# A change to a kernel

A Trainium2 kernel in raw Bass. Each change is traced through the code before it is run; then its result is given, and at the end why.

## The inputs

From the reference program:

~~~python
D_MODEL = 1024
BATCH = 1
SEQ = 512
DEPTH = 1
SSM_WIDTH = 512
SSM_GROUP = 16
SSM_GROUPS = SSM_WIDTH // SSM_GROUP
SSM_STATE = 64
DT_MIN = 0.001
DT_MAX = 0.1
N_HEADS = 8
N_KV_HEADS = 2
HEAD_DIM = 64
Q_PER_KV = N_HEADS // N_KV_HEADS
ATTN_WIDTH = N_HEADS * HEAD_DIM
KV_WIDTH = N_KV_HEADS * HEAD_DIM
WINDOW = 128
BLOCK = 128
SPLITS = (SSM_WIDTH,
          SSM_WIDTH + ATTN_WIDTH,
          SSM_WIDTH + ATTN_WIDTH + KV_WIDTH,
          SSM_WIDTH + ATTN_WIDTH + 2 * KV_WIDTH,
          SSM_WIDTH + ATTN_WIDTH + 2 * KV_WIDTH + D_MODEL)
IN_COLS = SSM_WIDTH + ATTN_WIDTH + 2 * KV_WIDTH + 2 * D_MODEL
N_GROUPS = 4
EXPERTS_PER_GROUP = 4
N_EXPERTS = N_GROUPS * EXPERTS_PER_GROUP
TOP_K = 2
D_EXPERT = 256
EPS = 1e-6
NEG = -1e30
kernel_name = "hybrid_s5_swa_sink_hmoe"
~~~

The reference program's inputs, by name, type and shape:

~~~text
x: float32 [1, 512, 1024]
norm_mix: float32 [1, 1024]
w_in: float32 [1, 1024, 3328]
ssm_lam_re: float32 [1, 32, 64]
ssm_lam_im: float32 [1, 32, 64]
ssm_log_dt: float32 [1, 32]
ssm_b_re: float32 [1, 32, 64, 16]
ssm_b_im: float32 [1, 32, 64, 16]
ssm_c_re: float32 [1, 32, 16, 64]
ssm_c_im: float32 [1, 32, 16, 64]
ssm_d: float32 [1, 512]
w_ssm_glu_val: float32 [1, 512, 1024]
w_ssm_glu_gate: float32 [1, 512, 1024]
q_norm: float32 [1, 64]
k_norm: float32 [1, 64]
attn_sinks: float32 [1, 8]
w_attn_up: float32 [1, 512, 1024]
w_out: float32 [1, 1024, 1024]
norm_ffn: float32 [1, 1024]
w_coarse: float32 [1, 1024, 4]
w_fine: float32 [1, 1024, 16]
w_expert_up: float32 [1, 16, 1024, 512]
w_expert_down: float32 [1, 16, 256, 1024]
~~~

## The kernel

This version passes the check below. Parts that the changes do not touch are left out, as marked.

~~~python
import math
from contextlib import ExitStack
import concourse.bass as bass
from concourse import mybir
F32 = mybir.dt.float32
F32R = mybir.dt.float32r
I32 = mybir.dt.int32
U32 = mybir.dt.uint32
ALU = mybir.AluOpType
ACT = mybir.ActivationFunctionType
AX_X = mybir.AxisListType.X
P = 128
# ... lines 13 to 19 left out
def hybrid_layer(nc, x, norm_mix, w_in, lam_re, lam_im, log_dt, b_re, b_im, c_re, c_im, d_skip,
                 w_glu_val, w_glu_gate, q_norm, k_norm, sinks, w_attn_up, w_out, norm_ffn,
                 w_coarse, w_fine, w_up, w_down, out):
    SEQ, D = x.shape[1], x.shape[2]
    DC = D // P
    TT = SEQ // P
    SSM_W = d_skip.shape[1]
    CT_ = SSM_W // P
    GROUPS, STATE = lam_re.shape[1], lam_re.shape[2]
    GCH = b_re.shape[3]
    ST = GROUPS * STATE // P
    SPC = ST // CT_
    SUB = 4
    CH = SEQ // SUB
    TCH = 2 * GCH
    HEADS, HD = sinks.shape[1], q_norm.shape[1]
    KVH = 2
    QPK = HEADS // KVH
    AW = HEADS * HD
    KW = KVH * HD
    NG = w_coarse.shape[2]
    NE = w_fine.shape[2]
    EPG = NE // NG
    DE = w_down.shape[2]
    UP_N = 2 * DE
    CAP = P
    MORE = SEQ // CAP - 1
    EARLY = 2
# ... lines 48 to 52 left out
    with ExitStack() as ctx:
        def sb(name, shape, dt=F32):
            return ctx.enter_context(nc.sbuf_tensor(name, shape, dt))
        def sem(name):
            return ctx.enter_context(nc.semaphore(name))
        SLOT = DC * 512
        DOWN = 2 * D
        SSM_FLOATS = 2 * 512 + 2 * 512 + 2 * SPC * (SUB + 1) * TCH + 512 + 2 * 512 + 2 * 512 + 2 * 512 + 6 * 512
        PIECE = DC * 256
        sizes = dict(raw=2 * PIECE, pair=4 * PIECE, ht=2 * SLOT, uz=CT_ * 512, qy=4 * 512, gs=SLOT, ga=SLOT, u4=ST * CH,
                     att=3 * 1024, v=TT * KW, kt=KVH * SEQ, ssm=max(SSM_FLOATS, 4 * DOWN))
# ... lines 64 to 66 left out
        arenas = [sb("arena_front", [P, n_front]), sb("arena_back", [P, sum(sizes.values()) - n_front])]
# ... lines 68 to 71 left out
        def part(name, start, size, /, **dims):
            o = at[name] + start
            v = arenas[0][:, o:o + size] if name in front else arenas[1][:, o - n_front:o - n_front + size]
            if dims:
                v = v.rearrange("row (%s) -> row %s" % (" ".join(dims), " ".join(dims)),
                                **{k: d for k, d in list(dims.items())[1:]})
            return v
# ... lines 79 to 95 stand in the diff
        uT = part("uz", 0, CT_ * 512, c=CT_, j=SUB, n=CH)
        zT = part("uz", 0, CT_ * 512, c=CT_, t=SEQ)
        qT = part("qy", 0, 4 * 512, h=4, t=SEQ)
        u4 = part("u4", 0, ST * CH, s=ST, n=CH)
# ... lines 100 to 106 left out
        def R(i):
            return part("att", i * P, P)[0:ST, :]
# ... lines 109 to 121 left out
        Ec, Es = spart("Ec", q=SPC, n=CH), spart("Es", q=SPC, n=CH)
        w1T = spart("w1T", f=2, q=SPC, n=P)
# ... lines 124 to 137 stand in the diff
        ones = sb("ones", [P, P])
        slot_no = sb("slot_no", [P, CAP])
        neg_dist = sb("neg_dist", [P, 2 * P])
        tok_id = sb("tok_id", [P, TT])
        e_no = sb("e_no", [P, NE])
        e_rev = sb("e_rev", [P, NE])
        par_i = sb("par_i", [P, 1], I32)
# ... lines 145 to 152 stand in the diff
        ssq = sb("ssq", [P, 2 * TT])
        rstd = sb("rstd", [P, 2 * TT])
# ... lines 155 to 157 left out
        prm = sb("prm", [P, 7, ST])
        b_raw = spart("Sre", 0, 512, f=2, s=ST, h=GCH)
        c_raw = spart("Sim", 0, 512, f=2, c=CT_, p=STATE)
        c_exp = part("ga", 0, 1024, f=2, c=CT_, g=2, p=STATE)
# ... lines 162 to 167 left out
        rw = sb("rw", [P, DC, NG + NE])
# ... lines 169 to 175 stand in the diff
        flag = sb("flag", [1, 1], I32)
        idx_all = sb("idx_all", [P, NE], U32)
        gate_all = sb("gate_all", [P, NE])
        idx = sb("idx", [P, 2], U32)
        gate = sb("gate", [P, 1])
# ... lines 181 to 183 left out
        pj = [bank("pj0"), bank("pj1")]
        tp = [bank("tp0"), bank("tp1")]
# ... lines 186 to 198 stand in the diff
        sq_done = sem("sq_done")
        var_done = sem("var_done")
        rstd_done = sem("rstd_done")
        xn_done = sem("xn_done")
        hT_done = sem("hT_done")
        pj_full, tp_full = sem("pj_full"), sem("tp_full")
        pj_free = [sem("pj_free0"), sem("pj_free1")]
        tp_free = [sem("tp_free0"), sem("tp_free1")]
# ... lines 207 to 212 left out
        prm_act, prm_dve = sem("prm_act"), sem("prm_dve")
        rows_done, prm_done, cexp_done, ct_done, bbd_done = (sem(n) for n in ("rows_done", "prm_done", "cexp_done", "ct_done", "bbd_done"))
# ... lines 215 to 219 left out
        z_sq, z_arg, z_th, z_done = (sem(n) for n in ("z_sq", "z_arg", "z_th", "z_done"))
        mg_full, mg_act, mg_free, merged_done = (sem(n) for n in ("mg_full", "mg_act", "mg_free", "merged_done"))
        x2_done = sem("x2_done")
        n2_done, h2T_done, lg_full = (sem(n) for n in ("n2_done", "h2T_done", "lg_full"))
# ... lines 224 to 227 left out
        pick_done, idx_full, idx_done = (sem(n) for n in ("pick_done", "idx_full", "idx_done"))
        gathered = [sem("gathered0"), sem("gathered1")]
        y_stored = [sem("y_stored0"), sem("y_stored1")]
        xt_full, xt_done, up_full, th_done, act_done = (sem(n) for n in ("xt_full", "xt_done", "up_full", "th_done", "act_done"))
        at_full, at_done, dn_full, y_scaled = (sem(n) for n in ("at_full", "at_done", "dn_full", "y_scaled"))
        o_pick, o_idxf, o_idx, o_gath, o_xt, o_xtd, o_up = (sem(n) for n in ("o_pick", "o_idxf", "o_idx", "o_gath", "o_xt", "o_xtd", "o_up"))
# ... lines 234 to 238 left out
        pj_order, tp_order = [], []
# ... lines 240 to 250 stand in the diff
        for i in range(2 * DC + 1):
# ... lines 252 to 261 left out
        n_pj, n_tp = len(pj_order), len(tp_order)
        def uses(order, key):
            n = order.index(key)
            return n, n % 2, n // 2
        KV0 = SSM_W + AW
        G0 = KV0 + 2 * KW
        pieces = [("in", 0), ("in", 256), ("in", KV0), ("in", SSM_W), ("in", SSM_W + 256)] + \
                 [("in", G0 + 256 * i) for i in range(DC)] + [("merge", P * m) for m in range(DC)] + \
# ... lines 270 to 277 stand in the diff
            if n < P_QKV:
                eng.wait_ge(pj_full, pj_order.index(("u", 2 * n + 1)) + 1)
            elif n < P_G:
                eng.wait_ge(pj_full, pj_order.index(("qkv", TT * (n - P_QKV + 1) - 1)) + 1)
            elif n < P_M:
                eng.wait_ge(pj_full, pj_order.index(("gate", 2 * (n - P_G) + 1)) + 1)
# ... lines 284 to 290 stand in the diff
            else:
                eng.wait_ge(low_done_v, on_dve.index(n) + 1)
        def piece_loads(n):
# ... lines 294 to 312 stand in the diff
            return part("att", (m % 2) * 1536, 1536, f=3, t=SEQ)
        def bc(v, shape):
            return v.broadcast_to(shape)
# ... lines 316 to 318 left out
        def _(sp):
            for t in range(TT):
                sp.dma_start(x_in[:, t, :], x[0, t * P:(t + 1) * P, :]).then_inc(x_loaded[t], 16)
            def load_piece(n):
                kind, c0 = pieces[n]
# ... lines 324 to 336 left out
            for f, m in enumerate((b_re, b_im)):
                v = m[0].rearrange("(s g) p h -> g p s h", g=2)
                for gl in range(2):
# ... lines 340 to 346 stand in the diff
                sp.dma_start(qg[h * HD:(h + 1) * HD, 1:2], k_norm[0].rearrange("(p o) -> p o", o=1)).then_inc(small_loaded, 16)
            sp.dma_start(sink[:], sinks[0:1, :].broadcast_to([P, HEADS])).then_inc(small_loaded, 16)
            sp.dma_start(rw[:, :, 0:NG], w_coarse[0].rearrange("(k p) n -> p k n", p=P)).then_inc(small_loaded, 16)
            sp.dma_start(rw[:, :, NG:NG + NE], w_fine[0].rearrange("(k p) n -> p k n", p=P)).then_inc(small_loaded, 16)
            load_piece(2)
            load_piece(3)
            sp.wait_ge(uT_done, CT_)
            for j in range(SUB):
                for q in range(SPC):
                    sp.dma_start(u4[j * TCH:(j + 1) * TCH, q::SPC, :],
                                 uT[q * TCH:(q + 1) * TCH, :, j, :]).then_inc(u4_loaded, 16)
# ... lines 358 to 378 stand in the diff
                    sp.dma_start(ring[r].rearrange("p (k n) -> p k n", k=DC),
# ... lines 380 to 402 left out
        def _(g):
            n_pool = [0]
            def link(ins):
                n_pool[0] += 1
                ins.then_inc(pool_chain, 1)
                g.wait_ge(pool_chain, n_pool[0])
# ... lines 409 to 411 left out
            g.affine_select(out=ident[:], in_=ident[:], compare_op=ALU.not_equal, fill=1.0, base=0,
                            pattern=[[-1, P]], channel_multiplier=1).then_inc(const_ready, 1)
            g.iota(par_i[:], pattern=[[0, 1]], base=0, channel_multiplier=1).then_inc(const_ready, 1)
            g.wait_ge(const_ready, 1)
            def inverse_root(dst, src, width, ready, n, done):
                g.wait_ge(ready, n)
# ... lines 418 to 423 stand in the diff
            g.iota(slot_no[:], pattern=[[1, CAP]], base=0, channel_multiplier=0,
                   allow_small_or_imprecise_dtypes=True).then_inc(const_ready, 1)
            g.iota(tok_id[:], pattern=[[P, TT]], base=0, channel_multiplier=1,
                   allow_small_or_imprecise_dtypes=True).then_inc(const_ready, 1)
# ... lines 428 to 520 left out
        def _(act):
# ... lines 522 to 547 stand in the diff
                act.activation(uT[:, c].rearrange("p j n -> p n j"), pj[b][:].rearrange("p (n j) -> p n j", j=SUB),
                               ACT.Copy).then_inc(pj_free[b], 1)
                act.wait_ge(pj_free[b], uses(pj_order, ("u", c))[2] + 1)
                act.sem_inc(uT_done, 1)
                if c == 2:
                    split_high(2)
            for j in range(3 * TT):
                n, b, _ = uses(pj_order, ("qkv", j))
# ... lines 556 to 644 left out
            for m in range(DC):
# ... lines 646 to 649 left out
                act.activation(merge_tmp(m)[:, 0, :], merge_banks(m)[0][:], ACT.Tanh, scale=0.25).then_inc(mg_act, 1)
                if m:
                    merged_high(m - 1)
            merged_high(DC - 1)
# ... lines 654 to 660 stand in the diff
                    act.dma_start(h2_rows[(t - 1) * P:t * P, :], xg[(t - 1) % 2]).then_inc(h2_stored[t - 1], 16)
            act.wait_ge(n2_done, TT)
            act.dma_start(h2_rows[(TT - 1) * P:, :], xg[(TT - 1) % 2]).then_inc(h2_stored[TT - 1], 16)
# ... lines 664 to 696 left out
            with act.If(over > 0):
                for b in range(2):
                    act.wait_ge(y_stored[b], 8 * NE)
                with act.Fori(0, MORE) as j:
                    with act.Fori(0, NE) as e:
# ... lines 702 to 706 left out
                        for h in range(2):
                            act.activation(y_out[0][:, h * 512:(h + 1) * 512], mb[h][:], ACT.Copy,
                                           scale=gate[:, 0:1]).then_inc(o_y, 1)
# ... lines 710 to 713 left out
        def _(v):
            n_dve = [0]
            def mark(ins):
                n_dve[0] += 1
                ins.then_inc(dve_chain, 1)
            def settle():
                v.wait_ge(dve_chain, n_dve[0])
            def link(ins):
                mark(ins)
                settle()
# ... lines 724 to 748 stand in the diff
            v.wait_ge(prm_act, 1)
            dt_bc = bc(ldt[:, 1, :].rearrange("s (g o) -> s g o", o=1), [ST, 2, STATE])
            g2 = lambda i: R(i).rearrange("s (g p) -> s g p", g=2)
            tt(g2(2), g2(0), dt_bc, ALU.mult).then_inc(prm_dve, 1)
# ... lines 753 to 755 left out
            link(stt(R(4), R(10), -TWO_PI_HIGH, R(3), ALU.mult, ALU.add))
            link(stt(R(4), R(10), -TWO_PI_LOW, R(4), ALU.mult, ALU.add))
# ... lines 758 to 797 stand in the diff
            settle()
            link(ts(R(17), R(13), 1.0, None, ALU.subtract))
# ... lines 800 to 805 left out
            mark(tt(R(20), R(20), R(21), ALU.subtract))
            settle()
# ... lines 808 to 815 stand in the diff
            for f in range(2):
# ... lines 817 to 820 left out
            n, b, used = uses(tp_order, ("prm",))
# ... lines 822 to 966 left out
            def scan_tile(c):
# ... lines 968 to 971 left out
                X, Y = (mb[i][:].rearrange("p (q n) -> p q n", q=SPC) for i in range(2))
# ... lines 973 to 1054 left out
            for m in range(DC):
# ... lines 1056 to 1063 left out
                v.sem_inc(mg_free, 1)
                link(stt(t3[:, 1, :], ts_gate[:, m, :], 1.0, t3[:, 1, :], ALU.add, ALU.mult))
                stt(t3[:, 1, :], t3[:, 1, :], 0.25, t3[:, 2, :], ALU.mult, ALU.add).then_inc(merged_done, 1)
                if m:
# ... lines 1068 to 1088 stand in the diff
            s_ = lambda i: rs_[:, i, :]
            col = lambda i: s_(i).rearrange("p (t o) -> p t o", o=1)
# ... lines 1091 to 1122 left out
            link(tt(s_(9), s_(8), s_(4), ALU.mult))
            link(tt(s_(10), s_(9), s_(6), ALU.mult))
# ... lines 1125 to 1132 stand in the diff
            link(ts(r(7), r(6), -float(4 * SEQ), float(4 * SEQ), ALU.mult, ALU.add))
            tt(pos[:].rearrange("p e t -> p t e"), r(10), r(7), ALU.add).then_inc(route_done, 1)
            v.wait_ge(route_done, 1)
            for e in range(NE):
                if e >= 2:
                    v.wait_ge(idx_full, e - 1)
                tt(pick[e % 2], bc(slot_no[:].rearrange("p (o n) -> p o n", o=1), [P, TT, CAP]),
                   bc(pos[:, e, :].rearrange("p (t o) -> p t o", o=1), [P, TT, CAP]), ALU.is_equal).then_inc(pick_done, 1)
                if e in (EARLY + 1, NE - 1):
# ... lines 1142 to 1150 stand in the diff
                link(tt(r(9), r(oh), r(10), ALU.mult))
                link(v.tensor_reduce(s_(12), r(9), AX_X, ALU.add))
# ... lines 1153 to 1156 left out
                link(v.tensor_copy(dest[:, k, :], s_(11)))
# ... lines 1158 to 1175 stand in the diff
                    rows_turned(1 - r_, i * 2 + (r_ + 2))
            swiglu(0, NE - 1)
# ... lines 1178 to 1180 left out
            with v.If(over > 0):
                for b in range(2):
                    v.wait_ge(y_stored[b], 8 * NE)
                with v.Fori(0, MORE) as j:
                    ts(pos[:], pos[:], float(-CAP), None, ALU.add).then_inc(o_pos, 1)
                    v.wait_ge(o_pos, j + 1)
                    v.sem_inc(gather_turn, 1)
                    with v.Fori(0, NE) as e:
                        tt(pick[0], bc(slot_no[:].rearrange("p (o n) -> p o n", o=1), [P, TT, CAP]),
                           bc(pos[:, bass.ds(e, 1), :].rearrange("p e (t o) -> p (e t) o", o=1), [P, TT, CAP]),
# ... lines 1191 to 1201 stand in the diff
                        stt(act_e[0], a1_e[0], 0.5, pj[0][:, DE:UP_N], ALU.mult, ALU.mult).then_inc(o_act, 1)
# ... lines 1203 to 1212 left out
        def _(pe):
            def fill(order, frees, key):
                n, b, used = uses(order, key)
                if used:
                    pe.wait_ge(frees[b], used)
                return b
# ... lines 1219 to 1232 left out
            def piece_ready(n):
                pe.wait_ge(high_done, n + 1)
# ... lines 1235 to 1241 stand in the diff
                w = piece_w(P_U + c // 2, k=DC, n=256)
                b = fill(pj_order, pj_free, ("u", c))
# ... lines 1244 to 1254 stand in the diff
                for k in range(2):
                    ins = pe.transpose(tp[b][:, k * P:(k + 1) * P],
                                       qk_nrm[j % 4][:, 2 * k:2 * k + 2, :].rearrange("p h d -> p (h d)"), ident[:])
                ins.then_inc(tp_full, 1)
            for j in range(3 * TT):
                if j % TT == 0:
                    piece_ready(P_QKV + j // TT)
                w = piece_w(P_QKV + j // TT, k=DC, n=256)
# ... lines 1263 to 1275 stand in the diff
                turn_qk(j)
# ... lines 1277 to 1395 left out
            def turn_norm2(t):
                pe.wait_ge(n2_done, t + 1)
                if t:
                    pe.wait_ge(h2T_done, 2 * t)
                else:
                    for b in range(2):
                        pe.wait_ge(tp_free[b], (n_tp + 1 - b) // 2)
                for f in range(2):
                    for k in range(4):
                        ins = pe.transpose(tp[f][:, k * P:(k + 1) * P], xg[t % 2][:, (4 * f + k) * P:(4 * f + k + 1) * P], ident[:])
                    ins.then_inc(tp_full, 1)
            def router(t):
                pe.wait_ge(h2T_done, 2 * (t + 1))
                for k in range(DC):
# ... lines 1410 to 1430 stand in the diff
            pe.matmul(sc[0][:, 0:TT * NE], before[:], flat(6), start=True, stop=False)
            pe.matmul(sc[0][:, 0:TT * NE], ones[:], flat(7), start=False, stop=True).then_inc(lg_full, 1)
            pe.matmul(mb[0][:, 0:NE], ones[:], cnt[:], start=True, stop=True).then_inc(lg_full, 1)
# ... lines 1434 to 1443 stand in the diff
                for f in range(2):
                    if not (isinstance(e, int) and e == 0):
                        pe.wait_ge(xt_done, e * 2 + (f - 1))
# ... lines 1447 to 1458 left out
            def turn_act(n4, e):
                e4 = (n4 + 3) % 4
# ... lines 1461 to 1500 left out
            with pe.If(over > 0):
                w = ring[0].rearrange("p (k n) -> p k n", k=DC)
                with pe.Fori(0, MORE) as j:
                    with pe.Fori(0, NE) as e:
# ... lines 1505 to 1511 stand in the diff
                        for k in range(DC):
                            ins = pe.transpose(tp[k // 4][:, (k % 4) * P:(k % 4 + 1) * P], xg[0][:, k * P:(k + 1) * P], ident[:])
                        ins.then_inc(o_xt, 1)
                        pe.wait_ge(o_xtd, (b + 1) * 2)
# ... lines 1516 to 1531 left out
_OUTS = [((1, 512, 1024), 'float32')]
# ... lines 1533 to 1548 left out
    got = tuple(r.results[0][f"out_{i}_dram"] for i in range(len(_OUTS)))
    return got[0]
~~~

## The check

Each version is built for the chip and then run in the instruction-level simulator with its race detector on. The run must end, and the outputs must be finite and agree with the reference within bounds. A version can fail by a data race, a semaphore race, a deadlock, NaN or inf, wrong values, a read of memory that it has not written, or a refusal by the build. The simulator fills memory that was never written with NaN and refuses most reads of bytes that still belong to an earlier tile. The race detector takes semaphore waits and drains, with what follows from them, as order. Queue order serves between TensorE's matmuls and transposes, except in the row-tile case below; on another engine it does not order a compute instruction's write after an earlier compute instruction's read, whatever the distance. It also counts as data races, when nothing orders them, two engines on one PSUM bank and 32-partition quadrant, reads included; two matmuls from different row tiles of one tiling mode into one bank and quadrant; and two Pool instructions in which different Q7 cores both read or both write the same 16 partitions, the cores being counted from each operand's start partition. A wait on an engine's compute instruction covers its earlier compute instructions. Most reads of SBUF or PSUM bytes last written under another tensor's name are refused, padding included.

## Change 1, to the kernel above

~~~diff
--- before.py
+++ after.py
@@ -79,17 +79,18 @@
         def rounded(name, where, start, shape):
             return nc.alloc_sbuf_tensor_at(name, shape, F32R, offset=arena_at + 4 * (at[where] + start))
         raw = [part("raw", s * PIECE, PIECE) for s in range(2)]
-        w_high = [rounded(f"w_high{s}", "pair", 2 * s * PIECE, [P, PIECE]) for s in range(2)]
-        w_low = [rounded(f"w_low{s}", "pair", (2 * s + 1) * PIECE, [P, PIECE]) for s in range(2)]
+        places = [("pair", 0), ("pair", 2 * PIECE), ("ht", 0), ("ht", 2 * PIECE)]
+        w_high = [rounded(f"w_high{s}", name, o, [P, PIECE]) for s, (name, o) in enumerate(places)]
+        w_low = [rounded(f"w_low{s}", name, o + PIECE, [P, PIECE]) for s, (name, o) in enumerate(places)]
         h_high = rounded("h_high", "ht", 0, [P, DC, SEQ])
         h_low = rounded("h_low", "ht", SLOT, [P, DC, SEQ])
         m_high = rounded("m_high", "gs", 0, [P, DC, SEQ])
         m_low = rounded("m_low", "ga", 0, [P, DC, SEQ])
-        ring = [part("raw", 0, SLOT), part("ht", 0, SLOT), part("pair", 0, SLOT), part("pair", SLOT, SLOT)]
         down = [part("ssm", s * DOWN, DOWN, k=2, n=D) for s in range(4)]
         x_in = part("gs", 0, SLOT, t=TT, d=D)
         xn = part("ga", 0, SLOT, t=TT, d=D)
-        h_tmp = [part("kt", 512 * i, 512, k=4, n=P) for i in range(2)]
+        mix_gain = part("qy", 0, D)
+        ffn_gain = part("kt", 0, D)
         x2 = part("uz", 0, SLOT, t=TT, d=D)
         ts_gate = part("gs", 0, SLOT, m=DC, t=SEQ)
         ta_gate = part("ga", 0, SLOT, m=DC, t=SEQ)
@@ -124,14 +125,14 @@
         w1 = spart("w1", f=2, q=SPC, i=SUB, c=TCH)
         tb = [spart(f"t{i}", q=SPC, n=CH) for i in range(4)]
         Sre, Sim = spart("Sre", q=SPC, n=CH), spart("Sim", q=SPC, n=CH)
-        xg = [part("ht", SLOT + D * i, D) for i in range(2)]
-        xgT = [part("ht", SLOT + 2 * D + D * i, D, k=DC, n=P) for i in range(2)]
+        xg = [part("raw", D * i, D) for i in range(2)]
+        xgT = [part("raw", 2 * D + D * i, D, k=DC, n=P) for i in range(2)]
         y_out = [part("gs", D * i, D) for i in range(2)]
         th_e = [part("gs", 2048 + 256 * i, 256) for i in range(2)]
         a1_e = [part("gs", 2560 + 256 * i, 256) for i in range(2)]
         act_e = [part("gs", 3072 + 256 * i, 256) for i in range(2)]
         actT = [part("gs", 3584 + 256 * i, 256, k=2, n=P) for i in range(2)]
-        pick = [part("u4", 512 * i, 512, t=TT, n=CAP) for i in range(2)]
+        pick = [rounded(f"pick{i}", "u4", 512 * i, [P, TT, CAP])[:] for i in range(2)]
         gath = [part("pair", D * i, D) for i in range(2 * TT)]
         ident = sb("ident", [P, P])
         before = sb("before", [P, P])
@@ -145,8 +146,6 @@
         par = sb("par", [P, 3])
         half_col = sb("half_col", [P, 16])
         halfpi = sb("halfpi", [P, 1])
-        g_mix = sb("g_mix", [P, DC])
-        g_ffn = sb("g_ffn", [P, DC])
         d_col = sb("d_col", [P, CT_])
         qg = sb("qg", [P, 3])
         sink = sb("sink", [P, HEADS])
@@ -169,7 +168,7 @@
         rt = part("att", 0, 12 * TT * NE, f=12, t=TT, e=NE)
         lg = part("att", 768, TT * (NG + NE), t=TT, n=NG + NE)
         rs_ = sb("rs_", [P, 16, TT])
-        tg = part("att", 1024, NE * TT * 2, e=NE, t=TT, n=2)
+        tg = rounded("tg", "att", 1024, [P, NE, TT, 4])
         pos = sb("pos", [P, NE, TT])
         cnt = sb("cnt", [P, NE])
         flag_f = sb("flag_f", [P, 1])
@@ -186,13 +185,14 @@
         sc = [bank("sc0"), bank("sc1")]
         mb = [bank("m0"), bank("m1")]
         const_ready = sem("const_ready")
-        small_loaded, rows_loaded, gain_loaded = sem("small_loaded"), sem("rows_loaded"), sem("gain_loaded")
+        small_loaded, rows_loaded = sem("small_loaded"), sem("rows_loaded")
+        mix_gain_loaded, ffn_gain_loaded = sem("mix_gain_loaded"), sem("ffn_gain_loaded")
         x_loaded = [sem(f"x_loaded{t}") for t in range(TT)]
         x_again = sem("x_again")
         ring_loaded = [sem(f"ring_loaded{s}") for s in range(4)]
         raw_loaded = [sem("raw_loaded0"), sem("raw_loaded1")]
         high_done, low_done_v, low_done_p = sem("high_done"), sem("low_done_v"), sem("low_done_p")
-        ht_tmp_done, h_high_done = sem("ht_tmp_done"), sem("h_high_done")
+        h_high_done = sem("h_high_done")
         zy_high, zy_low = sem("zy_high"), sem("zy_low")
         m_high_done, m_low_done = sem("m_high_done"), sem("m_low_done")
         down_loaded = [sem(f"down_loaded{s}") for s in range(4)]
@@ -240,11 +240,9 @@
         for t in range(TT):
             tp_order += [("h", t, f) for f in range(2)]
         pj_order += [("u", c) for c in range(CT_)]
-        tp_order += [("prm",)]
+        tp_order += [("prm",), ("ct", 0), ("ct", 1)]
         for j in range(3 * TT):
             pj_order += [("qkv", j)]
-            if j == 0:
-                tp_order += [("ct", 0), ("ct", 1)]
             if j >= 2:
                 tp_order += [("qkt", j - 2)]
         tp_order += [("qkt", j) for j in range(3 * TT - 2, 3 * TT)]
@@ -270,8 +268,12 @@
                  [("out", 256 * i) for i in range(D // 256)]
         NP = len(pieces)
         P_U, P_QKV, P_G, P_M, P_OUT = 0, 2, 5, 5 + DC, 5 + 2 * DC
-        on_pool = [n for n in range(NP) if P_G <= n < P_M]
+        NOUT = NP - P_OUT
+        on_pool = [n for n in range(NP) if n == 0 or P_G <= n < P_M]
         on_dve = [n for n in range(NP) if n not in on_pool]
+        def split_place(n):
+            return n % 2 if n < P_OUT + 2 else 2 + n % 2
+        ring = [part(name, o, SLOT) for name, o in (places[split_place(P_OUT + e)] for e in range(4))]
         def piece_size(n):
             return 3 * 512 if pieces[n][0] == "merge" else PIECE
         def piece_used(eng, n):
@@ -284,7 +286,7 @@
             elif n < P_OUT:
                 eng.wait_ge(mg_full, 3 * (n - P_M + 1))
             else:
-                eng.wait_ge(pj_full, n_pj + TT * (n - P_OUT + 1))
+                eng.wait_ge(pj_full, n_pj + NOUT * (TT - 1) + n - P_OUT + 1)
         def low_ready(eng, n):
             if n in on_pool:
                 eng.wait_ge(low_done_p, on_pool.index(n) + 1)
@@ -294,19 +296,22 @@
             return sum(16 * (3 if pieces[j][0] == "merge" else 1) for j in range(n % 2, n + 1, 2))
         def split_high(n):
             nc.scalar.wait_ge(raw_loaded[n % 2], piece_loads(n))
-            if n >= 2:
+            if n >= P_OUT + 2:
+                piece_used(nc.scalar, P_OUT - 1)
+            elif n >= 2:
                 piece_used(nc.scalar, n - 2)
             z = piece_size(n)
-            nc.scalar.activation(w_high[n % 2][:, 0:z], raw[n % 2][:, 0:z], ACT.Copy).then_inc(high_done, 1)
+            nc.scalar.activation(w_high[split_place(n)][:, 0:z], raw[n % 2][:, 0:z], ACT.Copy).then_inc(high_done, 1)
         def split_low(eng, n):
             eng.wait_ge(high_done, n + 1)
             z = piece_size(n)
-            eng.tensor_tensor(w_low[n % 2][:, 0:z], raw[n % 2][:, 0:z], w_high[n % 2][:, 0:z].bitcast(F32), ALU.subtract
+            s = split_place(n)
+            eng.tensor_tensor(w_low[s][:, 0:z], raw[n % 2][:, 0:z], w_high[s][:, 0:z].bitcast(F32), ALU.subtract
                               ).then_inc(low_done_p if n in on_pool else low_done_v, 1)
         def piece_w(n, /, **dims):
             z = piece_size(n)
             pat = "p (%s) -> p %s" % (" ".join(dims), " ".join(dims))
-            return [w[n % 2][:, 0:z].rearrange(pat, **dims) for w in (w_high, w_low)]
+            return [w[split_place(n)][:, 0:z].rearrange(pat, **dims) for w in (w_high, w_low)]
         def merge_banks(m):
             return [pj[0], sc[0], mb[0]] if m % 2 == 0 else [pj[1], sc[1], mb[1]]
         def merge_tmp(m):
@@ -340,7 +345,6 @@
                     sp.dma_start(b_raw[gl * STATE:(gl + 1) * STATE, f], v[gl]).then_inc(small_loaded, 16)
             for f, m in enumerate((c_re, c_im)):
                 sp.dma_start(c_raw[:, f], m[0].rearrange("(c g) h p -> (g h) c p", c=CT_)).then_inc(small_loaded, 16)
-            sp.dma_start(g_ffn[:], norm_ffn[0].rearrange("(k p) -> p k", p=P)).then_inc(small_loaded, 16)
             sp.dma_start(d_col[:], d_skip[0].rearrange("(k p) -> p k", p=P)).then_inc(small_loaded, 16)
             for h in range(2):
                 sp.dma_start(qg[h * HD:(h + 1) * HD, 0:1], q_norm[0].rearrange("(p o) -> p o", o=1)).then_inc(small_loaded, 16)
@@ -358,21 +362,15 @@
             for n in range(4, NP):
                 if n == P_OUT:
                     sp.wait_ge(zy_low, 2)
+                    sp.dma_start(ffn_gain, norm_ffn[0:1, :].broadcast_to([P, D])).then_inc(ffn_gain_loaded, 16)
                     sp.dma_start(x2[:, :, :], x[0].rearrange("(t p) d -> p t d", p=P)).then_inc(x_again, 16)
                 load_piece(n)
             for e in range(4):
-                if e == 0:
-                    for n in range(NP - 2, NP):
-                        low_ready(sp, n)
-                elif e == 1:
-                    piece_used(sp, P_OUT - 1)
-                else:
-                    piece_used(sp, max(n for n in range(NP) if n % 2 == e % 2))
+                sp.dma_start(down[e], w_down[0, e].rearrange("(k p) n -> p k n", p=P)).then_inc(down_loaded[e], 16)
+            for e in range(4):
+                piece_used(sp, P_OUT + e)
                 sp.dma_start(ring[e].rearrange("p (k n) -> p k n", k=DC),
                              w_up[0, e].rearrange("(k p) n -> p k n", p=P)).then_inc(ring_loaded[e], 16)
-                if e == 0:
-                    sp.wait_ge(z_done, CT_)
-                sp.dma_start(down[e], w_down[0, e].rearrange("(k p) n -> p k n", p=P)).then_inc(down_loaded[e], 16)
             with sp.Fori(0, NE // 4 - 1) as i:
                 for r in range(4):
                     sp.wait_ge(up_full, i * 4 + (r + 1))
@@ -418,6 +416,7 @@
                 g.tensor_tensor(dst, src, half_col[:, 0:width], ALU.pow).then_inc(done, 1)
             for t in range(TT):
                 inverse_root(rstd[:, t:t + 1], ssq[:, t:t + 1], 1, var_done, t + 1, rstd_done)
+            split_low(g, 0)
             link(g.memset(ones[:], 1.0))
             g.affine_select(out=before[:], in_=ones[:], compare_op=ALU.is_gt, fill=0.0, base=0,
                             pattern=[[1, P]], channel_multiplier=-1).then_inc(const_ready, 1)
@@ -522,26 +521,27 @@
             act.dma_start(R(0), lam_re[0].rearrange("(s g) p -> s (g p)", g=2)).then_inc(rows_loaded, 16)
             act.dma_start(R(1), lam_im[0].rearrange("(s g) p -> s (g p)", g=2)).then_inc(rows_loaded, 16)
             act.dma_start(ldt[:, 0, :], log_dt[0].rearrange("(s g) -> s g", g=2)).then_inc(rows_loaded, 16)
-            act.dma_start(g_mix[:], norm_mix[0].rearrange("(k p) -> p k", p=P)).then_inc(gain_loaded, 16)
+            act.dma_start(mix_gain, norm_mix[0:1, :].broadcast_to([P, D])).then_inc(mix_gain_loaded, 16)
             act.wait_ge(rows_loaded, 16 * 3)
             act.activation(ldt[:, 1, :], ldt[:, 0, :], ACT.Exp).then_inc(prm_act, 1)
             act.wait_ge(prm_dve, 1)
             act.activation(R(5), R(2), ACT.Exp).then_inc(prm_act, 1)
             act.activation(R(6), R(2), ACT.Exp, scale=float(SUB)).then_inc(prm_act, 1)
-            split_high(0)
             for t in range(TT):
                 act.wait_ge(x_loaded[t], 16)
                 act.activation(xn[:, t, :], x_in[:, t, :], ACT.Square, accum_out=ssq[:, t:t + 1]).then_inc(sq_done, 1)
-                if t == 0:
-                    act.wait_ge(prm_dve, 2)
-                    act.wait_ge(const_ready, 2)
-                    act.activation(R(7), R(4), ACT.Sin).then_inc(prm_act, 1)
-                    act.activation(R(8), R(9), ACT.Sin, scale=-1.0, bias=halfpi[0:ST, :]).then_inc(prm_act, 1)
-            split_high(1)
+            act.wait_ge(prm_dve, 2)
+            act.wait_ge(const_ready, 2)
+            act.activation(R(7), R(4), ACT.Sin).then_inc(prm_act, 1)
+            act.activation(R(8), R(9), ACT.Sin, scale=-1.0, bias=halfpi[0:ST, :]).then_inc(prm_act, 1)
             for n in range(2 * TT):
-                act.wait_ge(ht_tmp_done, n + 1)
                 t, f = n // 2, n % 2
-                act.activation(h_high[:, 4 * f:4 * f + 4, t * P:(t + 1) * P], h_tmp[f], ACT.Copy).then_inc(h_high_done, 1)
+                m, b, _ = uses(tp_order, ("h", t, f))
+                act.wait_ge(tp_full, m + 1)
+                act.activation(h_high[:, 4 * f:4 * f + 4, t * P:(t + 1) * P], tp[b][:].rearrange("p (k n) -> p k n", k=4),
+                               ACT.Copy).then_inc(h_high_done, 1)
+                if n in (TT - 1, 2 * TT - 1):
+                    split_high(n // TT)
             for c in range(CT_):
                 n, b, _ = uses(pj_order, ("u", c))
                 act.wait_ge(pj_full, n + 1)
@@ -654,7 +654,7 @@
             for n in range(P_OUT + 1, NP):
                 split_high(n)
             for t in range(TT):
-                act.wait_ge(x2_done, 3 * TT + t + 1)
+                act.wait_ge(x2_done, NOUT * (t + 1))
                 act.activation(part("att", t % 2 * D, D), x2[:, t, :], ACT.Square, accum_out=ssq[:, TT + t:TT + t + 1]).then_inc(sq_done, 1)
                 if t:
                     act.wait_ge(n2_done, t)
@@ -724,25 +724,26 @@
             tt, ts, stt = v.tensor_tensor, v.tensor_scalar, v.scalar_tensor_tensor
             def scale_tile(t):
                 v.wait_ge(rstd_done, t + 1)
-                ts(xn[:, t, :], x_in[:, t, :], rstd[:, t:t + 1], None, ALU.mult).then_inc(xn_done, 1)
+                stt(xn[:, t, :], x_in[:, t, :], rstd[:, t:t + 1], mix_gain, ALU.mult, ALU.mult).then_inc(xn_done, 1)
             def norm2(t):
                 v.wait_ge(sq_done, TT + t + 1)
                 mean_var(ssq[:, TT + t:TT + t + 1], D)
                 v.wait_ge(rstd_done, TT + t + 1)
                 if t == 0:
-                    v.wait_ge(mg_full, 3 * DC)
+                    v.wait_ge(ffn_gain_loaded, 16)
+                    for n in range(NP - 2, NP):
+                        low_ready(v, n)
                 if t >= 2:
                     v.wait_ge(h2_stored[t - 2], 16)
                     v.wait_ge(tp_full, n_tp + 2 * (t - 1))
-                ts(xg[t % 2], x2[:, t, :], rstd[:, TT + t:TT + t + 1], None, ALU.mult).then_inc(n2_done, 1)
+                stt(xg[t % 2], x2[:, t, :], rstd[:, TT + t:TT + t + 1], ffn_gain, ALU.mult, ALU.mult).then_inc(n2_done, 1)
             def norm2_turned(t):
                 if t >= 2:
                     v.wait_ge(lg_full, t - 1)
                 for f in range(2):
                     v.wait_ge(tp_full, n_tp + 2 * t + f + 1)
-                    tt(xgT[t % 2][:, 4 * f:4 * f + 4, :], tp[f][:].rearrange("p (k n) -> p k n", k=4), gain[f],
-                       ALU.mult).then_inc(h2T_done, 1)
-            gain = [bc(g_ffn[:, 4 * f:4 * f + 4].rearrange("p (k o) -> p k o", o=1), [P, 4, P]) for f in range(2)]
+                    v.tensor_copy(xgT[t % 2][:, 4 * f:4 * f + 4, :], tp[f][:].rearrange("p (k n) -> p k n", k=4)
+                                  ).then_inc(h2T_done, 1)
             def mean_var(dst, n):
                 ts(dst, dst, 1.0 / n, EPS, ALU.mult, ALU.add).then_inc(var_done, 1)
             v.wait_ge(rows_loaded, 16 * 3)
@@ -758,40 +759,27 @@
             link(ts(R(4), R(4), 3.1415925, -3.1415925, ALU.min, ALU.max))
             link(ts(R(9), R(4), -1.0, None, ALU.mult))
             tt(R(9), R(9), R(4), ALU.max).then_inc(prm_dve, 1)
-            for t in range(TT):
-                v.wait_ge(sq_done, t + 1)
-                mean_var(ssq[:, t:t + 1], D)
-                if t == 0:
-                    mark(tt(R(11), R(0), R(0), ALU.mult))
-                    link(tt(R(12), R(1), R(1), ALU.mult))
-                    link(tt(R(11), R(11), R(12), ALU.add))
-                    link(v.reciprocal(R(12), R(11)))
-                if t > 0:
-                    scale_tile(t - 1)
-            scale_tile(TT - 1)
-            v.wait_ge(gain_loaded, 16)
             def turned_low(n):
                 t, f = n // 2, n % 2
+                _, b, _ = uses(tp_order, ("h", t, f))
                 v.wait_ge(h_high_done, n + 1)
                 hs = (slice(None), slice(4 * f, 4 * f + 4), slice(t * P, (t + 1) * P))
-                tt(h_low[hs], h_tmp[f], h_high[hs].bitcast(F32), ALU.subtract).then_inc(hT_done, 1)
-            for n in range(2 * TT):
-                t, f = n // 2, n % 2
-                m, b, used = uses(tp_order, ("h", t, f))
-                if n >= 2:
-                    turned_low(n - 2)
-                    v.wait_ge(hT_done, n - 1)
-                v.wait_ge(tp_full, m + 1)
-                tt(h_tmp[f], tp[b][:].rearrange("p (k n) -> p k n", k=4),
-                   bc(g_mix[:, 4 * f:4 * f + 4].rearrange("p (k o) -> p k o", o=1), [P, 4, P]),
-                   ALU.mult).then_inc(tp_free[b], 1)
-                v.wait_ge(tp_free[b], used + 1)
-                v.sem_inc(ht_tmp_done, 1)
-                if n == 1:
-                    split_low(v, 0)
-            for n in range(2 * TT - 2, 2 * TT):
-                turned_low(n)
-            split_low(v, 1)
+                tt(h_low[hs], tp[b][:].rearrange("p (k n) -> p k n", k=4), h_high[hs].bitcast(F32), ALU.subtract
+                   ).then_inc(tp_free[b], 1)
+            v.wait_ge(mix_gain_loaded, 16)
+            for t in range(TT + 2):
+                if t < TT:
+                    v.wait_ge(sq_done, t + 1)
+                    mean_var(ssq[:, t:t + 1], D)
+                if t >= 2:
+                    turned_low(2 * t - 4)
+                    turned_low(2 * t - 3)
+                if 1 <= t <= TT:
+                    scale_tile(t - 1)
+            mark(tt(R(11), R(0), R(0), ALU.mult))
+            link(tt(R(12), R(1), R(1), ALU.mult))
+            link(tt(R(11), R(11), R(12), ALU.add))
+            link(v.reciprocal(R(12), R(11)))
             v.wait_ge(prm_act, 5)
             mark(tt(R(13), R(5), R(8), ALU.mult))
             mark(tt(R(14), R(5), R(7), ALU.mult))
@@ -808,8 +796,9 @@
             mark(tt(R(15), R(18), R(12), ALU.mult))
             link(tt(R(16), R(20), R(12), ALU.mult))
             v.sem_inc(rows_done, 1)
+            split_low(v, 1)
             v.wait_ge(const_ready, 4)
-            v.wait_ge(small_loaded, 16 * 15)
+            v.wait_ge(small_loaded, 16 * 14)
             link(ts(par_i[:], par_i[:], GCH, None, ALU.bitwise_and))
             link(ts(par[:, 0:1], par_i[:], 0.0, None, ALU.is_gt))
             link(ts(par[:, 1:2], par[:, 0:1], -1.0, 1.0, ALU.mult, ALU.add))
@@ -1068,21 +1057,20 @@
                     merged_low(m - 1)
             merged_low(DC - 1)
             v.wait_ge(x_again, 16)
-            for p_ in range(NP - P_OUT):
-                for t in range(TT):
-                    n = TT * p_ + t
+            for t in range(TT):
+                for p_ in range(NOUT):
+                    n = NOUT * t + p_
                     v.wait_ge(pj_full, n_pj + n + 1)
                     xs = x2[:, t, p_ * 256:(p_ + 1) * 256]
                     stt(xs, pj[n % 2][:, 0:256], 0.5, xs, ALU.mult, ALU.add).then_inc(x2_done, 1)
-                    if t == 0 and P_OUT + p_ + 1 < NP:
+                    if t == 0 and p_ + 1 < NOUT:
                         split_low(v, P_OUT + p_ + 1)
-                    if p_ == NP - P_OUT - 1 and t >= 1:
+                    if t and p_ == 0:
                         norm2(t - 1)
-                    if p_ == NP - P_OUT - 1 and t >= 2:
-                        norm2_turned(t - 2)
+                    if t and p_ == NOUT // 2:
+                        norm2_turned(t - 1)
             norm2(TT - 1)
-            for t in range(TT - 2, TT):
-                norm2_turned(t)
+            norm2_turned(TT - 1)
             v.wait_ge(lg_full, TT)
             link(v.tensor_copy(lg[:], sc[0][:, 0:TT * (NG + NE)].rearrange("p (t n) -> p t n", t=TT)))
             r = lambda i, n=NE: rt[:, i, :, 0:n]
@@ -1125,8 +1113,11 @@
             link(tt(r(8), r(3), bc(col(9), [P, TT, NE]), ALU.mult))
             link(tt(r(9), r(5), bc(col(10), [P, TT, NE]), ALU.mult))
             ev = lambda w: w.rearrange("p t e -> p e t")
-            mark(tt(tg[:, :, :, 1], ev(r(8)), ev(r(9)), ALU.add))
-            mark(v.tensor_copy(tg[:, :, :, 0], bc(tok_id[:, :].rearrange("p (o t) -> p o t", o=1), [P, NE, TT])))
+            link(tt(r(8), r(8), r(9), ALU.add))
+            for n in (0, 3):
+                mark(v.tensor_copy(tg[:, :, :, n], bc(tok_id[:, :].rearrange("p (o t) -> p o t", o=1), [P, NE, TT])))
+            link(v.tensor_copy(tg[:, :, :, 1], ev(r(8))))
+            mark(tt(tg[:, :, :, 2], ev(r(8)), tg[:, :, :, 1].bitcast(F32), ALU.subtract))
             settle()
             v.wait_ge(lg_full, TT + 1)
             link(v.tensor_copy(r(10), sc[0][:, 0:TT * NE].rearrange("p (t e) -> p t e", t=TT)))
@@ -1142,9 +1133,21 @@
                     k = 0 if e < NE - 1 else 1
                     lo, hi = (0, EARLY) if k == 0 else (EARLY, NE)
                     v.wait_ge(idx_full, hi)
-                    got = sc[k][:, 128:128 + 2 * (hi - lo)].rearrange("p (e n) -> p n e", n=2)
-                    v.tensor_copy(idx_all[:, lo:hi], got[:, 0, :])
-                    v.tensor_copy(gate_all[:, lo:hi], got[:, 1, :]).then_inc(idx_done, 1)
+                    got = sc[k][:, 128:128 + 4 * (hi - lo)].rearrange("p (e n) -> p e n", n=4)
+                    v.tensor_copy(idx_all[:, lo:hi], got[:, :, 0])
+                    v.tensor_reduce(gate_all[:, lo:hi], got[:, :, 1:3], AX_X, ALU.add).then_inc(idx_done, 1)
+            def rows_turned(e4, n):
+                for f in range(2):
+                    v.wait_ge(xt_full, n * 2 + (f - 1))
+                    v.tensor_copy(xgT[e4 % 2][:, 4 * f:4 * f + 4, :], tp[f][:].rearrange("p (k n) -> p k n", k=4)
+                                  ).then_inc(xt_done, 1)
+            def swiglu(e4, n):
+                b = e4 % 2
+                v.wait_ge(th_done, n)
+                stt(a1_e[b], th_e[b], 1.0, pj[b][:, 0:DE], ALU.add, ALU.mult).then_inc(act_done, 1)
+                v.wait_ge(act_done, n * 2 - 1)
+                stt(act_e[b], a1_e[b], 0.5, pj[b][:, DE:UP_N], ALU.mult, ALU.mult).then_inc(act_done, 1)
+            rows_turned(0, 1)
             for k, oh in enumerate((3, 5)):
                 link(tt(r(8), r(oh), bc(e_no[:].rearrange("p (o n) -> p o n", o=1), [P, TT, NE]), ALU.mult))
                 link(v.tensor_reduce(s_(11), r(8), AX_X, ALU.add))
@@ -1158,18 +1161,6 @@
             v.wait_ge(lg_full, TT + 2)
             link(v.tensor_reduce(flag_f[:], mb[0][:, 0:NE], AX_X, ALU.max))
             v.tensor_scalar(flag[0:1, 0:1], flag_f[0:1, 0:1], float(CAP), None, ALU.is_gt).then_inc(flag_done, 1)
-            def rows_turned(e4, n):
-                for f in range(2):
-                    v.wait_ge(xt_full, n * 2 + (f - 1))
-                    tt(xgT[e4 % 2][:, 4 * f:4 * f + 4, :], tp[f][:].rearrange("p (k n) -> p k n", k=4), gain[f],
-                       ALU.mult).then_inc(xt_done, 1)
-            def swiglu(e4, n):
-                b = e4 % 2
-                v.wait_ge(th_done, n)
-                stt(a1_e[b], th_e[b], 1.0, pj[b][:, 0:DE], ALU.add, ALU.mult).then_inc(act_done, 1)
-                v.wait_ge(act_done, n * 2 - 1)
-                stt(act_e[b], a1_e[b], 0.5, pj[b][:, DE:UP_N], ALU.mult, ALU.mult).then_inc(act_done, 1)
-            rows_turned(0, 1)
             with v.Fori(0, NE // 2 - 1) as i:
                 for r_ in range(2):
                     swiglu(r_, i * 2 + (r_ + 1))
@@ -1191,11 +1182,11 @@
                            ALU.is_equal).then_inc(o_pick, 1)
                         v.wait_ge(o_idxf, j * NE + e + 1)
                         v.tensor_copy(idx[:, 0:1], sc[0][:, 128:129])
-                        v.tensor_copy(gate[:, 0:1], sc[0][:, 129:130]).then_inc(o_idx, 1)
+                        v.tensor_reduce(gate[:, 0:1], sc[0][:, 129:131], AX_X, ALU.add).then_inc(o_idx, 1)
                         v.wait_ge(o_xt, j * NE + e + 1)
                         for f in range(2):
-                            tt(xgT[0][:, 4 * f:4 * f + 4, :], tp[f][:].rearrange("p (k n) -> p k n", k=4), gain[f],
-                               ALU.mult).then_inc(o_xtd, 1)
+                            v.tensor_copy(xgT[0][:, 4 * f:4 * f + 4, :], tp[f][:].rearrange("p (k n) -> p k n", k=4)
+                                          ).then_inc(o_xtd, 1)
                         v.wait_ge(o_th, j * NE + e + 1)
                         stt(a1_e[0], th_e[0], 1.0, pj[0][:, 0:DE], ALU.add, ALU.mult).then_inc(o_act, 1)
                         v.wait_ge(o_act, (j * NE + e) * 2 + 1)
@@ -1235,7 +1226,8 @@
                 low_ready(pe, n)
             both = lambda hl, *ix: tuple(x[(slice(None),) + ix] for x in hl)
             h_hl = (h_high, h_low)
-            pe.wait_ge(hT_done, 2 * TT)
+            for b in range(2):
+                pe.wait_ge(tp_free[b], TT)
             for c in range(CT_):
                 if c % 2 == 0:
                     piece_ready(P_U + c // 2)
@@ -1244,11 +1236,19 @@
                 c0 = c % 2 * P
                 product(pj[b][:], [(both(w, k, slice(c0, c0 + P)), both(h_hl, k, slice(None))) for k in range(DC)]
                         ).then_inc(pj_full, 1)
-            b = fill(tp_order, tp_free, ("prm",))
-            pe.wait_ge(rows_done, 1)
-            for i, src in enumerate((13, 14, 15, 16, 6, 8, 7)):
-                ins = pe.transpose(tp[b][:, i * ST:(i + 1) * ST], R(src), ident[0:ST, 0:ST])
-            ins.then_inc(tp_full, 1)
+                if c == 0:
+                    b = fill(tp_order, tp_free, ("prm",))
+                    pe.wait_ge(rows_done, 1)
+                    for i, src in enumerate((13, 14, 15, 16, 6, 8, 7)):
+                        ins = pe.transpose(tp[b][:, i * ST:(i + 1) * ST], R(src), ident[0:ST, 0:ST])
+                    ins.then_inc(tp_full, 1)
+                if c == 2:
+                    pe.wait_ge(cexp_done, 1)
+                    for f in range(2):
+                        b = fill(tp_order, tp_free, ("ct", f))
+                        for g in range(CT_):
+                            ins = pe.transpose(tp[b][:, g * P:(g + 1) * P], c_exp[:, f, g].rearrange("p g s -> p (g s)"), ident[:])
+                        ins.then_inc(tp_full, 1)
             def turn_qk(j):
                 pe.wait_ge(qk_norm, j + 1)
                 b = fill(tp_order, tp_free, ("qkt", j))
@@ -1263,13 +1263,6 @@
                 b = fill(pj_order, pj_free, ("qkv", j))
                 tok = slice(j % TT * P, (j % TT + 1) * P)
                 product(pj[b][:, 0:256], [(both(h_hl, k, tok), both(w, k, slice(None))) for k in range(DC)]).then_inc(pj_full, 1)
-                if j == 0:
-                    pe.wait_ge(cexp_done, 1)
-                    for f in range(2):
-                        b = fill(tp_order, tp_free, ("ct", f))
-                        for c in range(CT_):
-                            ins = pe.transpose(tp[b][:, c * P:(c + 1) * P], c_exp[:, f, c].rearrange("p g s -> p (g s)"), ident[:])
-                        ins.then_inc(tp_full, 1)
                 if j >= 2:
                     turn_qk(j - 2)
             for j in range(3 * TT - 2, 3 * TT):
@@ -1410,21 +1403,22 @@
                     ins = pe.matmul(sc[0][:, t * (NG + NE):(t + 1) * (NG + NE)], xgT[t % 2][:, k, :], rw[:, k, :],
                                     start=k == 0, stop=k == DC - 1)
                 ins.then_inc(lg_full, 1)
-            for p_ in range(NP - P_OUT):
-                piece_ready(P_OUT + p_)
-                w = piece_w(P_OUT + p_, k=DC, n=256)
-                for t in range(TT):
-                    n = TT * p_ + t
+            for t in range(TT):
+                for p_ in range(NOUT):
+                    if t == 0:
+                        piece_ready(P_OUT + p_)
+                    w = piece_w(P_OUT + p_, k=DC, n=256)
+                    n = NOUT * t + p_
                     if n >= 2:
                         pe.wait_ge(x2_done, n - 1)
                     product(pj[n % 2][:, 0:256], [(both(m_hl, k, slice(t * P, (t + 1) * P)), both(w, k, slice(None))) for k in range(DC)]
                             ).then_inc(pj_full, 1)
-                    if p_ == NP - P_OUT - 1 and t >= 2:
-                        turn_norm2(t - 2)
-                        router(t - 2)
-            for t in range(TT - 2, TT):
-                turn_norm2(t)
-                router(t)
+                    if t and p_ == NOUT // 2 - 1:
+                        turn_norm2(t - 1)
+                    if t and p_ == NOUT - 1:
+                        router(t - 1)
+            turn_norm2(TT - 1)
+            router(TT - 1)
             pe.wait_ge(r_pe, 1)
             pe.wait_ge(const_ready, 10)
             flat = lambda i: rt[:, i].rearrange("p t e -> p (t e)")
@@ -1434,10 +1428,10 @@
             pe.wait_ge(route_done, 1)
             for e in range(NE):
                 k = 0 if e < EARLY else 1
-                c0 = 128 + 2 * (e - EARLY * k)
+                c0 = 128 + 4 * (e - EARLY * k)
                 pe.wait_ge(pick_done, e + 1)
                 for t in range(TT):
-                    ins = pe.matmul(sc[k][:, c0:c0 + 2], pick[e % 2][:, t, :], tg[:, e, t, :], start=t == 0, stop=t == TT - 1)
+                    ins = pe.matmul(sc[k][:, c0:c0 + 4], pick[e % 2][:, t, :], tg[:, e, t, :], start=t == 0, stop=t == TT - 1)
                 ins.then_inc(idx_full, 1)
             def turn_rows(e4, e, n_rows):
                 pe.wait_ge(gathered[e4 % 2], n_rows)
@@ -1505,7 +1499,7 @@
                         b = j * NE + e
                         pe.wait_ge(o_pick, b + 1)
                         for t in range(TT):
-                            ins = pe.matmul(sc[0][:, 128:130], pick[0][:, t, :],
+                            ins = pe.matmul(sc[0][:, 128:132], pick[0][:, t, :],
                                             tg[:, bass.ds(e, 1), t, :].rearrange("p e n -> p (e n)"), start=t == 0, stop=t == TT - 1)
                         ins.then_inc(o_idxf, 1)
                         pe.wait_ge(o_gath, (b + 1) * 16)
~~~

### Trace

1. Hunks in order.
 - Split places become four (`pair`, `ht`). `ring` is built from them. `h_tmp` goes, and `mix_gain` (`qy`) and `ffn_gain` (`kt`) arrive.
 - `xg`/`xgT` move to `raw`; `pick` and `tg` become F32R tensors; `g_mix`/`g_ffn` go.
 - Semaphores: gain semaphores split, `ht_tmp_done` dropped.
 - `tp_order` is reworded; piece 0's low half goes to Pool; `split_place`, `piece_used` and `split_high` change.
 - SP: a gain load is added, down loads go first, and the ring waits change.
 - ACT: Squares first, `h_high` read straight from `tp`, `x2_done` count.
 - DVE: gain in the scale, `turned_low` from `tp`, the `small_loaded` count, output loop t-outer, four-column `tg`, `rows_turned` earlier.
 - PE: waits on `tp_free`, moved `prm`/`ct` transposes, t-outer output loop, four-wide index matmuls.

2. Numbers: DC=8, TT=4, PIECE=2048, SLOT=4096, P_M=13, P_OUT=21, NP=25, NOUT=4. Pieces 21, 22, 23, 24 get places 1, 0, 3, 2. `ht` is 8192 floats, and places 2 and 3 fill it exactly. `ring[e]` covers the high and low halves of piece 21+e.

3. Can piece 23 or 24 overwrite live `h_high`/`h_low`? `split_high` calls `piece_used(nc.scalar, P_OUT - 1)`, that is `mg_full` >= 24, all merge products. The gate products that read h precede them on PE, so the overwrite is ordered. The low half waits on `high_done`.

4. Ring loads: `piece_used(sp, P_OUT + e)` waits `pj_full` >= n_pj + 4*3 + e + 1. In the t-outer loop the last use of piece 21+e is n = 12+e, which brings `pj_full` to n_pj+13+e. The counts match. PE reads the ring under the arena name, as the DMA wrote it.

5. Down loads lost `sp.wait_ge(z_done, CT_)`. Does anything still order the `ssm` region? SP waited `zy_low` >= 2, the split of z and y. In addition, each raw buffer is reused by `load_piece`, whose wait is left out; the `zy_low` wait is printed. Splitting z needs z finished, so the region's old readers are behind it as far as the printed lines tell.

6. `xg`/`xgT` in `raw`: `norm2(0)` runs at (t=1, p_=0), after `split_low` of 22, 23, 24 at t=0. It waits `low_ready` for 23 and 24. Those splits waited `high_done` 25, so ACT's raw reads are done as well. `xgT` is written later on the same engine, behind those waits.

7. Opening section. ACT: four Squares, then Sin behind `prm_dve` 2 and `const_ready` 2. DVE issued its second `prm_dve` increment before its loop, and Pool's constants precede. `prm_act` totals 1+2+2=5, as awaited.
 DVE loop: t=0 `mean_var(0)`; t=1 `mean_var(1)`, `scale_tile(0)`; t=2 `mean_var(2)`, `turned_low(0)`, `turned_low(1)`, `scale_tile(1)`; t=5 `turned_low(6)`, `turned_low(7)`. Each `turned_low` pair needs transposes of a tile scaled one trip earlier, so no cycle forms.

8. `tp` banks: ACT reads after `tp_full`, DVE reads after `h_high_done`, and DVE then increments `tp_free[b]`. The two readers never overlap, and PE's next fill waits on DVE. Eight h entries give four increments per bank; PE waits `tp_free[b]` >= TT for both. That covers `h_low`, and through DVE's wait also `h_high`. Dropping `hT_done` leaves no printed waiter.

9. Pool: `split_low(g, 0)` waits `high_done` 1, which ACT issues after n=3. Those transposes need scaled tiles 0 and 1, whose rstd Pool computed first. The constants ahead of it feed DVE's `const_ready` 4, waited for after the h loop. No cycle. `on_pool.index(0)` is 0, so later Pool pieces shift by one in order.

10. Does DVE's `small_loaded` 16*14 match? b 4, c 2, d 1, qg 4, sink 1, rw 2 make 14. Exact.

11. `prm` at c=0 waits `rows_done`, which needs h, Exp and Sin results on DVE. `ct` at c=2 waits `cexp_done`; the lines producing it are left out. DVE's needs up to the prm transposes are met by c=0, and the order of `tp` keys is unchanged: prm, ct0, ct1, then qkt. Piece 1's low half is issued after `rows_done` without needing c=2. `c_exp` lies on `xn`; DVE passed `h_high_done` 8, which followed every transpose of `xn`.

12. Gains. `mix_gain` is loaded before any qT and awaited by `mix_gain_loaded`. `ffn_gain` lies on kT; its load follows `zy_low` 2, which follows the attention output, so the kT reads are finished. Values: gain is applied once, in `xg`, so stored rows already carry it; each later multiply by gain became a copy. Consistent.

13. Output loop, t=1. PE products p_=0 and p_=1, then `turn_norm2(0)` needs `n2_done` 1: DVE issues `norm2(0)` after p_=0, with `x2_done` >= 4 satisfied for ACT's Square. Product p_=2 waits `x2_done` 5, and p_=3 waits 6. DVE at p_=2 runs `norm2_turned(0)` with the transposes already issued; `router(0)` then waits `h2T_done` 2.
 For t=3, `norm2(2)` waits `tp_full` n_tp+2 and `h2_stored[0]`, both past; `norm2_turned(2)` waits `lg_full` 1. The tail handles tile 3. The DVE read of `x2` is ordered through `x2_done`, `sq_done`, `var_done` and `rstd_done`. No stall.

14. `tg` spans att 1024 to 1280; `lg` ends at 848. Columns 0 and 3 take token ids, 1 the rounded gate, 2 the remainder after a `link`. All four are written under the name `tg` before `route_done`. ACT's Square scratch there precedes through `sq_done`. `pick` is written and read under its own name.
 Both matmul operands are F32R. Picks are 0 or 1 and ids are at most 511. Columns 1 and 2 are summed by `tensor_reduce` over `got[:, :, 1:3]` into an fp32 result, one PSUM input, which is legal for VectorE. Columns reach 184 in `sc[1]`, within the 512 fp32 columns that the Trainium skill's PSUM page gives one bank.

15. `rows_turned(0, 1)` before the `dest` work: it needs gathered rows, which depend on `idx_done` issued inside the preceding loop. Pool's gather lines are left out; nothing printed makes them need `dest` or the flag. `xgT[0]` is free since DVE waited `lg_full` TT.

16. Weighing. No fault is established. The riskiest new access is the ring load over the resident output weights, closed by `piece_used(sp, P_OUT + e)` with its matching count; next is `xg` over `raw`, closed by `low_ready(v, n)`. The remaining doubt sits in left-out lines around `cexp_done` and the gathers. The forecast is a pass.

Verdict before the run: it passes the check (chance of passing: 82 in 100).

### Result

The version passed the check.

## Why change 1 passed

A near version failed with a data race:

~~~text
RaceCondition: Single-core race (core 0)
WRITE(arena_front) without proper synchronization with prior op READ(w_high0_49) which is PE instruction #1750, but this WRITE is only synchronized with PE instructions through #1747. The current op is SDMA packets on HWDGE queue of SP (qSPDynamicHW) engines 0,1,2,3,4,5,6,7,8,9,10,11,12,13,14,15 (#81 on engine 0).
Prior Instruction I-5213 :  PE Matmult out=[dt.float32@pj1_set:[[512, 128], [1, 256]]] in=[dt.float32r@w_high0_49_set:[[2048, 128], [1, 256]], dt.float32r@m_low_60_set+384:[[4096, 128], [1, 128]]] start_tensor_calc=False stop_tensor_calc=False tile_size=(128, 128) tile_position=(0, 0) 
[cut]
~~~

From that version to this one:

~~~diff
--- before.py
+++ after.py
@@ -87,5 +87,4 @@
         m_high = rounded("m_high", "gs", 0, [P, DC, SEQ])
         m_low = rounded("m_low", "ga", 0, [P, DC, SEQ])
-        ring = [part("pair", 0, SLOT), part("pair", SLOT, SLOT), part("ht", 0, SLOT), part("ht", SLOT, SLOT)]
         down = [part("ssm", s * DOWN, DOWN, k=2, n=D) for s in range(4)]
         x_in = part("gs", 0, SLOT, t=TT, d=D)
@@ -275,4 +274,5 @@
         def split_place(n):
             return n % 2 if n < P_OUT + 2 else 2 + n % 2
+        ring = [part(name, o, SLOT) for name, o in (places[split_place(P_OUT + e)] for e in range(4))]
         def piece_size(n):
             return 3 * 512 if pieces[n][0] == "merge" else PIECE
~~~

The riskiest access is SP's `w_up` load into memory that still holds resident output weights. `split_place` gives pieces 21, 22, 23, 24 the places 1, 0, 3, 2. SP waits `piece_used(sp, P_OUT + e)`, which is `pj_full` >= n_pj + 13 + e. The t-outer loop last uses piece 21+e at n = 12+e, so the count is right only if `ring[e]` is the place of piece 21+e. `places[split_place(P_OUT + e)]` makes it so.

The near version listed `pair` 0 first, so `ring[0]` was place 0, which holds piece 22, while SP waited only for piece 21 (n = 12). The message fits: the SP queue writes `arena_front` with nothing ordering it after PE #1750's read of `w_high0`, with output on `pj1` and `m_low+384`, the last token tile. That is n = 13, piece 22's last product. By the same count `ring[2]`, on piece 24's place, also waited one product too few; the message does not show it. `ring[1]` and `ring[3]` waited one longer than needed.

The deciding rule is in the code: a buffer's wait must cover the last use of the piece living in that buffer. The message shows that SP's write was ordered only through #1747. The pass says nothing about the chip, which was not run.

The trace in hindsight. The forecast was right. Steps 2 and 4 decided it: the places 1, 0, 3, 2 and the count n_pj+13+e recount correctly. The near version had the same places and count; it lacked what step 2 says of `ring`, that `ring[e]` covers piece 21+e. Steps 3, 5, 9, 11, 12 and 15 lean partly on left-out lines: the gate products' place on PE, the old readers of `ssm` and kT, Pool's instructions, the producer of `cexp_done`, and the gathers. The pass settles those doubts for the simulator: no race or hang arose there.

To carry over. When several resident weight pieces share memory with a later load, derive both the buffer and the wait from the same piece number, and check the place-to-piece map by hand for each index.
